# A change to a kernel

A Trainium2 kernel in raw Bass. Each change is traced through the code before it is run; then its result is given, and at the end why.

## The inputs

From the reference program:

~~~python
D_MODEL = 1024
BATCH = 1
SEQ = 512
DEPTH = 1
DEC_BATCH = 1
DEC_SEQ = 512
PAST_LEN = 128
GRID_W = 64
EPS = 1e-6
SSD_HEAD_DIM = 64
D_INNER = D_MODEL // 2
SSD_HEADS = D_INNER // SSD_HEAD_DIM
SSD_GROUPS = 2
SSD_STATE = 64
SSD_CHUNK = 128
CONV_W = 4
CONV_LEFT = (CONV_W - 1) // 2
CONV_CH = D_INNER + 2 * SSD_GROUPS * SSD_STATE
DT_MIN = 0.001
DT_MAX = 0.1
NA_HEADS = 4
NA_HEAD_DIM = D_MODEL // 16
NA_WIDTH = NA_HEADS * NA_HEAD_DIM
NA_MAX_KH = 8
NA_KW = 16
POOL_WINDOWS = (2, 4, 8, 16)
POOL_GROUPS = 4
POOL_WIDTH = D_MODEL - D_INNER - NA_WIDTH
POOL_GROUP_DIM = POOL_WIDTH // POOL_GROUPS
D_MIX = D_INNER + NA_WIDTH + POOL_WIDTH
D_IN = D_INNER + CONV_CH + 2 * SSD_HEADS + 3 * NA_WIDTH + POOL_WIDTH
SPLIT_POINTS = (D_INNER, D_INNER + CONV_CH, D_INNER + CONV_CH + 2 * SSD_HEADS, D_INNER + CONV_CH + 2 * SSD_HEADS + NA_WIDTH, D_INNER + CONV_CH + 2 * SSD_HEADS + 2 * NA_WIDTH, D_INNER + CONV_CH + 2 * SSD_HEADS + 3 * NA_WIDTH)
N_MEM = 256
~~~

The reference program's inputs, by name, type and shape:

~~~text
x_prompt: float32 [1, 512, 1024]
x_sample: float32 [1, 512, 1024]
mem_prompt: float32 [1, 256, 1024]
mem_sample: float32 [1, 256, 1024]
norm_mix: float32 [1, 1024]
w_in: float32 [1, 1024, 2320]
conv_w: float32 [1, 4, 768]
conv_b: float32 [1, 768]
dt_bias: float32 [1, 2, 8]
a_log: float32 [1, 2, 8]
d_skip: float32 [1, 8]
ssd_norm: float32 [1, 512]
na_q_norm: float32 [1, 64]
na_k_norm: float32 [1, 64]
na_rpb: float32 [1, 4, 15, 31]
pool_w: float32 [1, 4, 64, 64]
pool_scale: float32 [1, 256]
w_out: float32 [1, 1024, 1024]
norm_xa: float32 [1, 1024]
norm_mem: float32 [1, 1024]
w_xq: float32 [1, 1024, 512]
w_xkv: float32 [1, 1024, 1024]
xq_norm: float32 [1, 128]
xk_norm: float32 [1, 128]
w_xo: float32 [1, 512, 1024]
norm_ffn: float32 [1, 1024]
w_router_group: float32 [1, 1024, 4]
b_router_group: float32 [1, 4]
w_router_expert: float32 [1, 1024, 32]
b_router_expert: float32 [1, 32]
w_e_gate: float32 [1, 32, 1024, 256]
w_e_up: float32 [1, 32, 1024, 256]
w_e_down: float32 [1, 32, 256, 1024]
~~~

## The kernel

This version passes the check below. Parts that the changes do not touch are left out, as marked.

~~~python
from contextlib import ExitStack
import concourse.bass as bass
import numpy as np
from concourse import mybir
F32 = mybir.dt.float32
F32R = mybir.dt.float32r
F16 = mybir.dt.float16
BF16 = mybir.dt.bfloat16
I32 = mybir.dt.int32
U32 = mybir.dt.uint32
ALU = mybir.AluOpType
ACT = mybir.ActivationFunctionType
AX_X = mybir.AxisListType.X
P = 128
D = 1024
KT = D // P
SEQS = 2
T = 512
TPS = T // P
NT = SEQS * TPS
EPS = 1e-6
NEG = -1e30
SSD_H, SSD_P, SSD_G, SSD_N = 8, 64, 2, 64
D_INNER = SSD_H * SSD_P
CONV_W = 4
GRID_W, ROWS = 64, 8
NA_H, NA_D, NA_KW = 4, 64, 16
RPB_R, RPB_C = 15, 31
POOL_D = 64
OFF_Z, OFF_XBC, OFF_DT = 0, 512, 1280
OFF_Q, OFF_V, OFF_U = 1296, 1808, 2064
N_MEM, XA_H, XA_D = 256, 4, 128
NG, EPG, NE = 4, 8, 32
DE = 256
NO = (2 * NT * P - 1) // P
NL = 8 + NE
U_QK, U_V, U_BCU, U_XS, U_Z = range(5)
U_MK, U_MV, U_OUT0, U_OUT1, U_XQ, U_XO = range(10, 16)
N_RAW = 2
LIMIT = 229344
N_BANKS = 8
N_FIRST = 2
N_CONST = 8
N_INIT = 8
N_RPOOL = 5
ROUND = 2.0 ** 23
def timeline():
    tl = []
    def mixed(main, *others):
        for group in spread(main, *others):
            tl.extend(group)
    def spread(main, *others):
        n, out = len(main), []
        for i, step in enumerate(main):
            out.append(list(step if isinstance(step, list) else [step]))
            for o in others:
                for x in o[len(o) * i // n:len(o) * (i + 1) // n]:
                    out[-1] += x if isinstance(x, list) else [x]
        return out
    def quarters(u):
        return [("w", u, q) for q in range(4)]
# ... lines 62 to 78 left out
        z, norm, h_t = [("z", "z", i) for i in tiles], [("norm", st, i) for i in nxt], [("hT", st, i) for i in nxt]
# ... lines 80 to 96 left out
    for i in range(-2, NT + 2):
        def on(j, *steps):
            return list(steps) if 0 <= j < NT else []
# ... lines 100 to 105 left out
        tl += on(i, ("xav", i))
        tl += on(i + 1, ("xs1", i + 1))
        tl += on(i + 2, ("hn1", "xq", i + 2), ("hn2", "xq", i + 2))
        tl += on(i - 2, ("rank", i - 2), ("slots", i - 2))
        if i == -1:
            tl.append(("norm", "xa", 2))
        if i < 0:
            tl += quarters(U_XO)[2 * i + 4:2 * i + 6]
        tl += on(i - 1, ("norm", "ffn", i - 1))
        tl += on(i, ("xo", i))
        tl += on(i - 1, ("hT", "ffn", i - 1), ("router", i - 1))
    return tl + [("place",)]
def lagged(st, tiles):
    out = []
    for i in tiles:
        out.append([("hn1", st, i)] + ([("hn3", st, i - 1)] if i > tiles[0] else []) + [("hn2", st, i)])
    return out + [[("hn3", st, tiles[-1])]]
def ssd_groups(s):
    dec, y, out = ([(kind, s, c) for c in range(TPS)] for kind in ("sdec", "sy", "sout"))
    back = [[("sback", s, 1), dec[0]]]
    return back + [[y[0]], [dec[1], out[0]], [y[1]], [dec[2], out[1]], [y[2]], [dec[3], out[2]], [y[3]], [out[3]]]
def bank_uses(step):
    kind = step[0]
# ... lines 129 to 157 left out
UNIT_OF = {"qk": U_QK, "z": U_Z, "mk": U_MK, "mv": U_MV, "xq": U_XQ}
class Plan:
    def __init__(self):
        self.tl = timeline()
        self.place = {}
        self.nth = {}
# ... lines 164 to 193 left out
        kind = step[0]
# ... lines 195 to 210 left out
    def unit_last(self, u):
        if u < 10:
            s, k = divmod(u, 5)
            t = s * TPS + TPS - 1
            return {U_QK: ("hn1", "qk", t), U_V: ("vc", s, 1), U_BCU: ("u", s, 1), U_XS: ("conv", s, 3),
                    U_Z: ("z", "z", t)}[k]
        return {U_MK: ("hn1", "mk", 3), U_MV: ("mv", "mv", 3), U_OUT0: ("out", "out", NT - 1, 0),
                U_OUT1: ("out", "out", NT - 1, 1), U_XQ: ("hn1", "xq", NT - 1), U_XO: ("xo", NT - 1)}[u]
    def ht_last(self, use):
        st, i = use[1], use[2]
        return {"mix": ("z", "z", i), "mem": ("mv", "mv", i), "out": ("out", "out", i, 1), "xa": ("hn1", "xq", i)}[st]
def encoder_layer(nc, dram, out):
    plan = Plan()
    TL = plan.tl
    ctx = ExitStack()
    with ctx:
        def sem(name):
            return ctx.enter_context(nc.semaphore(name))
        psum = ExitStack()
        bank = [psum.enter_context(nc.psum_tensor(f"bank{b}", [P, 512], F32)) for b in range(N_BANKS)]
        psum.close()
        xg_ps = ctx.enter_context(nc.psum_tensor("xg_ps", [P, 1024], F32))
        gu_ps = [ctx.enter_context(nc.psum_tensor(f"gu_ps{i}", [P, 512], F32)) for i in range(2)]
        hb_ps = ctx.enter_context(nc.psum_tensor("hb_ps", [P, 512], F32))
        r_ps = ctx.enter_context(nc.psum_tensor("r_ps", [P, 512], F32))
        y_ps = ctx.enter_context(nc.psum_tensor("y_ps", [P, 1024], F32))
        mix_dram = nc.dram_tensor("mix_scratch", (NT, P, KT, P), F32).ap()
        z_dram = nc.dram_tensor("gate_scratch", (NT, P, D_INNER), F32).ap()
        hn_dram = nc.dram_tensor("ffn_rows", (NT * P, D), F32).ap()
        px_dram = nc.dram_tensor("partial_rows", (NT * P, D), F32).ap()
# ... lines 241 to 243 left out
        def sb(name, shape, dt=F32):
            t = stk.enter_context(nc.sbuf_tensor(name, shape, dt))
            at[name] = nc.sbuf_base - int(np.prod(shape[1:])) * 4
            return t
        x_sb = sb("x_sb", [P, NT, D])
# ... lines 249 to 252 left out
        def carve(*shape):
            n = int(np.prod(shape))
            v = xfree[:, taken[0]:taken[0] + n]
            taken[0] += n
            assert taken[0] <= NT * D
            if len(shape) == 2:
                v = v.rearrange("p (a b) -> p a b", a=shape[0])
            elif len(shape) == 3:
                v = v.rearrange("p (a b c) -> p a b c", a=shape[0], b=shape[1])
            return v
# ... lines 263 to 308 left out
        def sm(name, shape, dt=F32):
            return mix_stack.enter_context(nc.sbuf_tensor(name, shape, dt))
# ... lines 311 to 378 left out
        NORMED = {"mix": (xn, gain), "mem": (xn, gain), "xa": (xn, gain), "ffn": (xn_ffn, gain_ffn)}
        def se(name, shape, base, off=0, dt=F32):
            return nc.alloc_sbuf_tensor_at(name, shape, dt, offset=at[base] + off)
# ... lines 382 to 384 left out
        N_EW = len(places)
        eraw = [se(f"eraw{i}", [P, 2048], b, o) for i, (b, o) in enumerate(places)]
        elo = [se(f"elo{i}", [P, 2048], b, o, F32R) for i, (b, o) in enumerate(places)]
        ghi = [se(f"ghi{i}", [P, 2, 4, DE], "x_sb", 2 * K4 * i, F32R) for i in range(3)]
# ... lines 389 to 391 left out
        xg = [se("xg0", [P, D], "Wl1", 2 * K4), se("xg1", [P, D], "Wl1", 3 * K4), se("xg2", [P, D], "xn", 4 * K4)]
        pg = [se(f"pg{i}", [P, D], "xn", K4 * i) for i in range(4)]
        small = [at["xkT"] + 6 * K4]
        def sw(name, shape, dt=F32):
            t = nc.alloc_sbuf_tensor_at(name, shape, dt, offset=small[0])
            small[0] += -(-int(np.prod(shape[1:])) * 4 // 32) * 32
            assert small[0] <= at["router_b"]
            return t
# ... lines 400 to 433 left out
        csum_done = sem("csum_done")
        slots_done = sem("slots_done")
        ids_done = sem("ids_done")
        g_in = sem("g_in")
        g_exp = sem("g_exp")
        vals_done = sem("vals_done")
        vals_full = sem("vals_full")
        meta_done = sem("meta_done")
        count_done = sem("count_done")
        x_st = sem("x_st")
        eraw_ld = [sem(f"eraw_ld{i}") for i in range(N_EW)]
        ghi_done = sem("ghi_done")
        dhi_done = sem("dhi_done")
        glo_done = sem("glo_done")
        first_low = sem("first_low")
        dlo_v = sem("dlo_v")
        g_used = sem("g_used")
        d_used = sem("d_used")
        zeroed = sem("zeroed")
        xg_ld = [sem(f"xg_ld{i}") for i in range(3)]
        pg_ld = [sem(f"pg_ld{i}") for i in range(4)]
        xg_full = sem("xg_full")
        xg_high = sem("xg_high")
        xg_low = sem("xg_low")
# ... lines 458 to 474 left out
        def expert(n):
            return n % NG * EPG + n // NG
        def piece(n, j):
            return (3 * n + j) % N_EW, (3 * n + j) // N_EW
        def fill(n, j):
            k, turn = piece(n, j)
            two = sum(x % 3 < 2 for x in range(k, 3 * n + j + 1, N_EW))
            return eraw_ld[k], 16 * (turn + 1 + two)
        def further(eng, body, first=None):
            eng.wait_ge(count_done, 1)
            count = eng.value_load(ovi[0:1, NO:NO + 1], min_val=0, max_val=NO)
            with eng.If(count > 0):
                if first is not None:
                    first()
                with eng.Fori(0, NO) as b:
                    with eng.If(b < count):
                        body(b)
# ... lines 492 to 498 left out
        xn_done = sem("xn_done")
# ... lines 500 to 547 left out
        def pb(step, j=0):
            return bank[plan.place[step, j] % N_BANKS]
        def wait_full(eng, step, j=0):
            n = plan.place[step, j]
            eng.wait_ge(full[n % N_BANKS], n // N_BANKS + 1)
        def wait_released(eng, step, j=0):
            own = plan.own_release(step, j)
            if own:
                eng.wait_ge(named[own[0]], own[1])
            else:
                n = plan.place[step, j]
                eng.wait_ge(free[n % N_BANKS], plan.free_no[step, j])
        def take(pe, step, j=0):
            n = plan.place[step, j]
            if n >= N_BANKS:
                wait_released(pe, *plan.use_at[n - N_BANKS])
            return bank[n % N_BANKS]
        def is_full(step, j=0):
            return full[plan.place[step, j] % N_BANKS]
        def is_free(step, j=0):
            return free[plan.place[step, j] % N_BANKS]
        def raw_of(step):
            return raw[plan.raw_no[step] % N_RAW]
        def wait_raw(eng, step):
            r = plan.raw_no[step]
            eng.wait_ge(raw_full[r % N_RAW], 32 * (r // N_RAW + 1))
        def ht_cols(step):
            i = plan.ht_no[step] % TPS
            return slice(i * P, (i + 1) * P)
        def unit_w(u):
            return Wh[u % 2], Wl[u % 2]
        def nth(*step):
            return plan.nth[step]
# ... lines 581 to 583 left out
        def softmax_step(s, m):
            return ("xs1", m) if s == 2 else ("na1", s, m)
        def sm_no(s, m):
            return softmaxes.index(softmax_step(s, m))
        def xw_no(s, backward, c):
            return 6 * s + (TPS - 1 - c if backward else TPS - 1 + c)
        def second_step(k):
            x = softmaxes[k]
            return ("xs2", x[1]) if x[0] == "xs1" else ("na2",) + x[1:]
        def prob_banks(x):
            return bank_uses(x)
        def wait_transposed(eng, k):
            if k:
                x = second_step(k - 1)
                for half in range(prob_banks(x)):
                    wait_full(eng, x, half)
        conv_steps = [x for x in TL if x[0] == "conv"]
        uses_u = [x[1:] for x in TL if x[0] == "u"]
        def decayed(pool, s, dr, c, per_head, heads):
            if dr:
                if (s, c) != (0, TPS - 1):
                    prev = ("sback", s, c + 1) if c < TPS - 1 else ("sy", s - 1, TPS - 2)
                    wait_full(pool, prev, 3 if prev[0] == "sy" else 0)
            else:
                prev = ("sy", s, c - 1) if c else ("sback", s, 1)
                wait_full(pool, prev, 3 if prev[0] == "sy" else 0)
            pool.tensor_tensor(heads(xw[:, :]), heads(xs[:, c, :]), per_head(wst[:, dr, c, :], SSD_P), ALU.mult)\
                .then_inc(xw_done, 1)
        def wait_na_pool(eng):
            eng.wait_ge(nao_st[SEQS - 1], 16 * 2)
            eng.wait_ge(po_st[SEQS - 1], 16 * 2)
        def wait_mixed(eng):
            eng.wait_ge(ssd_st[SEQS - 1], 16 * TPS)
            eng.wait_ge(nao_st[SEQS - 1], 16 * 2)
            eng.wait_ge(po_st[SEQS - 1], 16 * 2)
        chunks = [(s, c) for s in range(SEQS) for c in range(TPS)]
        def before(kind, step):
            return sum(x[0] == kind for x in TL[:TL.index(step)])
        HN_GROUPS = {"qk": (8, 64), "mk": (4, 128), "xq": (4, 128)}
        STEP_UNIT = {"qk": U_QK, "z": U_Z}
        def unit_for(st, i):
            if st in STEP_UNIT:
                return 5 * (i // TPS) + STEP_UNIT[st]
            return UNIT_OF[st]
        HT_STAGE = {"qk": "mix", "z": "mix", "mk": "mem", "mv": "mem", "xq": "xa"}
        def col_range(u):
            if u < 10:
                return {U_QK: ("w_in", OFF_Q, 512), U_V: ("w_in", OFF_V, 256), U_XS: ("w_in", OFF_XBC, 512),
                        U_Z: ("w_in", OFF_Z, 512)}[u % 5]
            return {U_MK: ("w_xkv", 0, 512), U_MV: ("w_xkv", 512, 512), U_OUT0: ("w_out", 0, 512),
                    U_OUT1: ("w_out", 512, 512), U_XQ: ("w_xq", 0, 512)}[u]
        block = ctx.enter_context(nc.Block())
        @block.sync
        def _(sp):
            def released_raw(r):
                step = plan.raws[r]
                if step[0] == "w":
                    sp.wait_ge(w_low, 1 + nth(*step))
                elif step[0] == "norm":
                    sp.wait_ge(xn_done, 1 + nth(*step))
                else:
                    sp.wait_ge(low, 2 * plan.ht_no[step] + 2)
# ... lines 646 to 728 left out
            def more_first():
                sp.wait_ge(o_v, 1)
                sp.wait_ge(g_used, 2 * NE)
            def more(b):
                e = sp.value_load(ovi[0:1, bass.ds(b, 1)], min_val=0, max_val=NE - 1)
                sp.wait_ge(d_used, b + NE)
                for j in range(3):
                    load_piece(e, j, j, f_ld[j])
            further(sp, more, more_first)
        @block.tensor
        def _(pe):
            def three(dst, ah, al, bh, bl, first, last):
                pe.matmul(dst, ah, bh, start=first, stop=False)
                pe.matmul(dst, ah, bl, start=False, stop=False)
                return pe.matmul(dst, al, bh, start=False, stop=last)
            def wait_ht(st, i):
                step = ("mixT", st, i) if st == "out" else ("hT", st, i)
                pe.wait_ge(low, 2 * plan.ht_no[step] + 2)
                return ht_cols(step)
            def wait_unit(u):
                pe.wait_ge(w_low, 1 + nth("w", u, 3))
            def tokens_by_weights(step, st, i, n=512):
                c = wait_ht(HT_STAGE[st], i)
                u = unit_for(st, i)
                wait_unit(u)
                wh, wl = unit_w(u)
                b = take(pe, step)
                for k in range(KT):
                    last = three(b[:, 0:n], hTh[:, k, c], hTl[:, k, c], wh[:, k * 512:k * 512 + n],
                                 wl[:, k * 512:k * 512 + n], k == 0, k == KT - 1)
                last.then_inc(is_full(step), 1)
            def channels_by_tokens(step, s, u, c0, m=P):
                wait_ht("mix", s * TPS + TPS - 1)
                wait_unit(u)
                wh, wl = unit_w(u)
                b = take(pe, step)
                for k in range(KT):
                    w = slice(k * 512 + c0, k * 512 + c0 + m)
                    last = three(b[0:m, :], wh[:, w], wl[:, w], hTh[:, k, :], hTl[:, k, :], k == 0, k == KT - 1)
                last.then_inc(is_full(step), 1)
            pe.wait_ge(first_ld, 16 * N_FIRST)
            for step in TL:
# ... lines 771 to 1021 left out
                elif kind == "router":
                    i = step[1]
                    pe.wait_ge(router_ld, 64)
                    for half in range(2):
                        wait_released(pe, ("hT", "ffn", i), half)
                    pe.wait_ge(r_pool, N_RPOOL)
                    b = take(pe, step)
# ... lines 1029 to 1048 left out
            def turn_rows(n):
                pe.wait_ge(xg_ld[n % 3], 16 * (n // 3 + 1))
                if n:
                    pe.wait_ge(xg_low, 2 * n)
                for k in range(KT):
                    ins = pe.transpose(xg_ps[:, k * P:(k + 1) * P], xg[n % 3][:, k:D:KT], ident[:, :])
                    if k % 4 == 3:
                        ins.then_inc(xg_full, 1)
            def gate_up(n):
                pe.wait_ge(xg_low, 2 * n + 2)
                if n > 1:
                    pe.wait_ge(hb_done, n - 1)
                for j in range(2):
                    g = 2 * n + j
                    if g:
                        pe.wait_ge(glo_done, g)
                    else:
                        pe.wait_ge(first_low, 1)
                    hi, lo = ghi[g % 3], elo[piece(n, j)[0]][:, :].rearrange("p (a k n) -> p a k n", a=2, k=4)
                    for kk in range(4):
                        k = 4 * j + kk
                        last = three(gu_ps[n % 2][:, :].rearrange("p (a n) -> p a n", a=2), xgH[n % 2][:, k, :],
                                     xgL[n % 2][:, k, :], hi[:, :, kk, :], lo[:, :, kk, :], k == 0, k == KT - 1)
                    last.then_inc(g_used, 1)
            def turn_hidden(n):
                pe.wait_ge(hb_done, n + 1)
                if n:
                    pe.wait_ge(hb_low, n)
                for k in range(2):
                    last = pe.transpose(hb_ps[:, k * P:(k + 1) * P], ehb[:, k:DE:2], ident[:, :])
                last.then_inc(hb_full, 1)
            def down(n):
                pe.wait_ge(hb_low, n + 1)
                pe.wait_ge(dlo_v, n + 1)
                if n:
                    pe.wait_ge(ey_done, n)
                lo = elo[piece(n, 2)[0]][:, :].rearrange("p (k n) -> p k n", k=2)
                for half in range(2):
                    c = slice(half * 512, half * 512 + 512)
                    for k in range(2):
                        last = three(y_ps[:, c], hbH[:, k, :], hbL[:, k, :], dhi[n % 2][:, k, c], lo[:, k, c], k == 0,
                                     k == 1)
                last.then_inc(d_used, 1)
# ... lines 1092 to 1107 left out
            def more_first():
                pe.wait_ge(o_v, 1)
                pe.wait_ge(meta_done, 1)
                for j in range(2 * NT):
                    last = pe.matmul(r_ps[:, 0:4 * (NO + 1)].rearrange("p (a b) -> p a b", a=4), oneh_p[:, j, :],
                                     idv3[:, j, :, :], start=j == 0, stop=j == 2 * NT - 1)
                last.then_inc(o_pe, 1)
                pe.wait_ge(hb_done, NE)
                pe.wait_ge(ey_done, NE)
# ... lines 1117 to 1142 left out
        def _(act):
            chain = [0]
            def link(ins):
                chain[0] += 1
                ins.then_inc(a_chain, 1)
                act.wait_ge(a_chain, chain[0])
            n = [0]
            def load(dst, src):
                act.dma_start(dst, src).then_inc(first_ld if n[0] < N_FIRST else const_ld, 16)
                n[0] += 1
            def row(ap, count, offset=0):
                return bass.AP(ap.tensor, offset, [[0, P], [1, count]])
# ... lines 1155 to 1158 left out
            load(rows[:, :], row(dram["l_rows"], 40))
            load(pw_sb[:, :, :], dram["pool_w"][0].rearrange("(m g) c d -> (g c) m d", g=2))
            load(p_inv[:, :, :], dram["c_inv"])
            load(bias_in[:, :, :, :, :], dram["l_bias_in"])
            load(bias_ed[:, :, :, :, :], dram["l_bias_ed"])
            load(mask, dram["c_mask"])
            assert n[0] == N_FIRST + N_CONST
            def copy(dst, src, **kw):
                return act.activation(dst, src, ACT.Copy, **kw)
            for step in TL:
                kind = step[0]
                if kind == "init":
                    act.wait_ge(const_ld, 16 * N_CONST)
                    act.activation(a_row[:, :], a_row[:, :], ACT.Exp).then_inc(init_a, 1)
                elif kind == "w":
                    u, q = step[1], step[2]
                    wait_raw(act, step)
                    if u >= 2:
                        prev = plan.unit_last(u - 2)
                        wait_full(act, prev, bank_uses(prev) - 1)
                    wh, _wl = unit_w(u)
                    src, dst = raw_of(step), wh
                    if u < 10 and u % 5 == U_V:
                        copy(wh[:, q * 1024:(q + 1) * 1024].rearrange("p (k n) -> p k n", k=2)[:, :, 0:272],
                             src[:, :].rearrange("p (k n) -> p k n", k=2)[:, :, 0:272]).then_inc(w_high, 1)
                    else:
                        copy(wh[:, q * 1024:(q + 1) * 1024], src[:, :]).then_inc(w_high, 1)
                elif kind == "norm":
                    st, i = step[1], step[2]
                    k = nth(*step)
                    if k and not (st == "ffn" and i == 0):
                        wait_full(act, [x for x in transposed if (x[1] == "ffn") == (st == "ffn")
                                        and TL.index(x) < TL.index(step)][-1], 1)
                    if st == "ffn" and i:
# ... lines 1193 to 1195 left out
                        src = raw_of(step)[:, :]
                    else:
                        if st == "xa":
                            act.wait_ge(x1, 1 + max(nth("out", "out", i, half) for half in range(2)))
                        else:
                            act.wait_ge(x2, 2 * i + 2)
                        src = x_sb[:, i, :]
                    act.activation(NORMED[st][0][:, :], src, ACT.Square, accum_out=ssq[:, k:k + 1]).then_inc(sq_done, 1)
                    if st == "ffn":
                        act.dma_start(px_dram[i * P:(i + 1) * P, :], x_sb[:, i, :]).then_inc(x_st, 16)
                elif kind == "hT" and step[1] == "ffn":
                    i = step[2]
                    for half in range(2):
                        wait_full(act, step, half)
                        if i and half == 0:
                            wait_full(act, ("router", i - 1))
                        copy(hf[:, 4 * half:4 * half + 4, :], pb(step, half)[:, :].rearrange("p (a b) -> p a b", a=4))\
                            .then_inc(is_free(step, half), 1)
                elif kind in ("hT", "mixT"):
# ... lines 1215 to 1243 left out
                elif kind == "dtp":
                    wait_full(act, step)
                    if step[1]:
                        act.wait_ge(conv_out, 1 + nth("conv", step[1] - 1, 3))
                    copy(cth[0:16, :], pb(step)[0:16, :]).then_inc(is_free(step), 1)
                elif kind == "dtt":
                    wait_full(act, step)
                    if step[1]:
                        act.wait_ge(dt_v, 4 * step[1])
                    copy(dtr[:, :, :].rearrange("p c h -> p (c h)"), pb(step)[:, 0:64]).then_inc(is_free(step), 1)
                elif kind == "vt":
                    s, m = step[1], step[2]
# ... lines 1256 to 1260 left out
                elif kind == "mv":
                    wait_full(act, step)
                    wait_na_pool(act)
                    copy(xv[:, step[2], :], pb(step)[:, :]).then_inc(is_free(step), 1)
                elif kind == "conv":
                    k = nth(*step)
# ... lines 1267 to 1270 left out
                elif kind == "convT":
                    s, m = step[1], step[2]
                    if m <= 4:
# ... lines 1274 to 1280 left out
                        dst = xs[:, :, m * P:(m + 1) * P] if m < 4 else btm[:, :, :]
                        copy(dst, src).then_inc(is_free(step), 1)
                elif kind == "u":
                    wait_full(act, step)
# ... lines 1285 to 1287 left out
                    else:
                        act.wait_ge(init_p, 2)
                    copy(up[:, 8:T + 8], pb(step)[:, :]).then_inc(is_free(step), 1)
                elif kind == "z":
                    k = nth(*step)
# ... lines 1293 to 1342 left out
                elif kind == "xav":
                    wait_full(act, step)
                    if step[1]:
                        wait_full(act, ("xo", step[1] - 1), 1)
                    copy(oTh[:, :], pb(step)[:, :]).then_inc(o_high, 1)
            def rows_high(n):
                if n > 1:
                    act.wait_ge(g_used, 2 * n - 2)
                for half in range(2):
                    act.wait_ge(xg_full, 2 * n + half + 1)
                    copy(xgH[n % 2][:, 4 * half:4 * half + 4, :],
                         xg_ps[:, half * 512:half * 512 + 512].rearrange("p (a b) -> p a b", a=4)).then_inc(xg_high, 1)
            def gate_high(n, j):
                g = 2 * n + j
                act.wait_ge(*fill(n, j))
                if g > 2:
                    act.wait_ge(g_used, g - 2)
                copy(ghi[g % 3][:, :, :, :].rearrange("p a k n -> p (a k n)"), eraw[piece(n, j)[0]][:, :])\
                    .then_inc(ghi_done, 1)
            def down_high(n):
                act.wait_ge(*fill(n, 2))
                if n > 1:
                    act.wait_ge(d_used, n - 1)
                copy(dhi[n % 2][:, :, :].rearrange("p k n -> p (k n)"), eraw[piece(n, 2)[0]][:, :]).then_inc(dhi_done, 1)
            def hidden_tanh(n):
                act.wait_ge(g_used, 2 * n + 2)
                if n:
                    act.wait_ge(hb_done, n)
                act.activation(eth[:, :], gu_ps[n % 2][:, 0:DE], ACT.Tanh, scale=0.5).then_inc(th_done, 1)
            def hidden_high(n):
                act.wait_ge(hb_full, n + 1)
                if n:
                    act.wait_ge(d_used, n)
                copy(hbH[:, :, :], hb_ps[:, 0:2 * P].rearrange("p (a b) -> p a b", a=2)).then_inc(hb_high, 1)
            act.wait_ge(x_st, 16 * NT)
            act.wait_ge(xn_done, 1 + nth("norm", "ffn", NT - 1))
            gate_high(0, 0)
            gate_high(0, 1)
            down_high(0)
            act.wait_ge(ids_done, 1)
            act.wait_ge(g_in, 1)
            act.activation(r_g[:, :, :], r_g[:, :, :], ACT.Exp)
            act.activation(r_t[:, 1, :], r_t[:, 0, :], ACT.Exp).then_inc(g_exp, 1)
            rows_high(0)
            gate_high(1, 0)
            hidden_tanh(0)
# ... lines 1389 to 1401 left out
            def more_first():
                act.wait_ge(g_used, 2 * NE)
                act.wait_ge(hb_low, NE)
            def more(b):
# ... lines 1406 to 1409 left out
                act.wait_ge(f_ld[2], 16 * b + 16)
                copy(dhi[0][:, :, :].rearrange("p k n -> p (k n)"), eraw[2][:, :]).then_inc(f_a, 1)
                act.wait_ge(f_pe, 3 * b + 1)
                copy(xgH[0][:, :, :].rearrange("p a b -> p (a b)"), xg_ps[:, :]).then_inc(f_a, 1)
                act.wait_ge(f_pe, 3 * b + 2)
                act.activation(eth[:, :], gu_ps[0][:, 0:DE], ACT.Tanh, scale=0.5).then_inc(f_a, 1)
                act.wait_ge(f_pe, 3 * b + 3)
                copy(hbH[:, :, :], hb_ps[:, 0:2 * P].rearrange("p (a b) -> p a b", a=2)).then_inc(f_a, 1)
            further(act, more, more_first)
        @block.vector
        def _(dve):
            chain = [0]
            def link(ins):
                chain[0] += 1
                ins.then_inc(s_chain, 1)
                dve.wait_ge(s_chain, chain[0])
            tt, ts, stt = dve.tensor_tensor, dve.tensor_scalar, dve.scalar_tensor_tensor
            dve.wait_ge(first_ld, 16 * N_FIRST)
            def derive_constants():
                dve.wait_ge(const_ld, 16 * N_CONST)
                dve.tensor_copy(tri_r[:, :, :], tri_in).then_inc(init, 1)
                ts(ones_r[:, :], ident[:, :], 0.0, 1.0, ALU.mult, ALU.add).then_inc(init, 1)
                ts(g_na[:, 0:1], g_na[:, 0:1], NA_D ** -0.5, None, ALU.mult).then_inc(init, 1)
                ts(g_xa[:, 0:1], g_xa[:, 0:1], XA_D ** -0.5, None, ALU.mult).then_inc(init, 1)
                ts(cwh[:, :, :], cw[:, :, :], 0.5, None, ALU.mult).then_inc(init, 1)
                ts(cbh[:, :], cb[:, :], 0.5, None, ALU.mult).then_inc(init, 1)
                tt(bias_in[:, :, :, :, :].rearrange("p a b r c -> p (a b r) c"),
                   bias_in[:, :, :, :, :].rearrange("p a b r c -> p (a b r) c"),
                   mask.unsqueeze(1).to_broadcast([P, 4 * ROWS, 32]), ALU.add).then_inc(init, 1)
                dve.wait_ge(init_a, 1)
                ts(a_row[:, :], a_row[:, :], -1.0, None, ALU.mult).then_inc(init, 1)
                dve.wait_ge(init, N_INIT)
                dve.wait_ge(init_p, 2)
            def per_head(v, n):
                return v.unsqueeze(2).to_broadcast([v.shape[0], v.shape[1], n])
            def heads(v, h):
                return v.rearrange("p (h d) -> p h d", h=h)
            def normalise(step):
                w = 256 if step[0] == "xs1" or step[2] < 3 else P
                if step[0] == "xs1":
                    wait_released(dve, step, 1)
                else:
                    dve.wait_ge(exp_done, 1 + nth(*step))
                link(dve.reciprocal(prs[:, :], psm[:, :]))
                tt(prob[:, :, 0:w], prob[:, :, 0:w], per_head(prs[:, :], w), ALU.mult).then_inc(prob_done, 1)
            for step in TL:
                kind = step[0]
                if kind == "init":
                    derive_constants()
                elif kind == "w":
                    u, q = step[1], step[2]
                    dve.wait_ge(w_high, 1 + nth(*step))
                    wh, wl = unit_w(u)
                    cols = slice(q * 1024, (q + 1) * 1024)
                    src, h, lo = raw_of(step)[:, :], wh[:, cols].bitcast(F32), wl[:, cols]
                    if u < 10 and u % 5 == U_V:
                        src, h, lo = (x.rearrange("p (k n) -> p k n", k=2)[:, :, 0:272] for x in (src, h, lo))
                    tt(lo, src, h, ALU.subtract).then_inc(w_low, 1)
                elif kind == "norm":
                    st, i = step[1], step[2]
# ... lines 1470 to 1474 left out
                    to, g = NORMED[st]
                    stt(to[:, :], src, rs[:, k:k + 1], g[:, :], ALU.mult, ALU.mult).then_inc(xn_done, 1)
                elif kind == "mixT" or kind == "hT" and step[1] != "ffn":
                    k = plan.ht_no[step]
                    c = ht_cols(step)
                    for half in range(2):
# ... lines 1481 to 1483 left out
                        tt(hTl[:, f, c], src.rearrange("p (a b) -> p a b", a=4), hTh[:, f, c].bitcast(F32),
                           ALU.subtract).then_inc(low, 1)
                elif kind == "hn1":
                    k = nth(*step)
# ... lines 1488 to 1559 left out
                elif kind == "dtv":
# ... lines 1561 to 1569 left out
                    link(dve.tensor_copy(laH[:, :, :], la[:, :, :]))
                    tt(laL[:, :, :], la[:, :, :], laH[:, :, :].bitcast(F32), ALU.subtract).then_inc(dt_v, 1)
                elif kind == "dt":
                    k = nth(*step)
# ... lines 1574 to 1724 left out
                elif kind == "xav":
                    dve.wait_ge(o_high, step[1] + 1)
                    tt(oTl[:, :], pb(step)[:, :], oTh[:, :].bitcast(F32), ALU.subtract).then_inc(o_low, 1)
                elif kind == "out":
                    i, half = step[2:]
                    wait_full(dve, step)
                    dve.wait_ge(x_ld[i // TPS], 16 * TPS)
                    r = slice(512 * half, 512 * half + 512)
                    tt(x_sb[:, i, r], x_sb[:, i, r], pb(step)[:, :], ALU.add).then_inc(x1, 1)
                elif kind == "xo":
                    i = step[1]
                    for half in range(2):
                        wait_full(dve, step, half)
                        r = slice(512 * half, 512 * half + 512)
                        tt(x_sb[:, i, r], x_sb[:, i, r], pb(step, half)[:, :], ALU.add).then_inc(x2, 1)
                elif kind == "router":
                    i = step[1]
# ... lines 1742 to 1787 left out
            def over(v, n):
                return v.unsqueeze(2).to_broadcast([P, v.shape[1], n])
            def along(v, n):
                return v.unsqueeze(1).to_broadcast([P, n, v.shape[1]])
            wait_released(dve, ("place",))
            tt(r_g[:, :, :], logits[:, :, 0:NG], gm8[:, :, 0:1].to_broadcast([P, NT, NG]), ALU.subtract)
            tt(r_t[:, 0, :], em8[:, :, 1], em8[:, :, 0], ALU.subtract).then_inc(g_in, 1)
            def rows_low(n):
                for half in range(2):
                    dve.wait_ge(xg_high, 2 * n + half + 1)
                    f = slice(4 * half, 4 * half + 4)
                    tt(xgL[n % 2][:, f, :], xg_ps[:, half * 512:half * 512 + 512].rearrange("p (a b) -> p a b", a=4),
                       xgH[n % 2][:, f, :].bitcast(F32), ALU.subtract).then_inc(xg_low, 1)
            def gate_low(n, j):
                g = 2 * n + j
                k = piece(n, j)[0]
                dve.wait_ge(ghi_done, g + 1)
                tt(elo[k][:, :], eraw[k][:, :], ghi[g % 3][:, :, :, :].rearrange("p a k n -> p (a k n)").bitcast(F32),
                   ALU.subtract).then_inc(glo_done, 1)
            def down_low(n):
                k = piece(n, 2)[0]
                dve.wait_ge(dhi_done, n + 1)
                tt(elo[k][:, :], eraw[k][:, :], dhi[n % 2][:, :, :].rearrange("p k n -> p (k n)").bitcast(F32),
                   ALU.subtract).then_inc(dlo_v, 1)
            def hidden(n):
                dve.wait_ge(th_done, n + 1)
                if n:
                    dve.wait_ge(hb_full, n)
                b = gu_ps[n % 2]
                stt(ehb[:, :], eth[:, :], 1.0, b[:, 0:DE], ALU.add, ALU.mult).then_inc(hb_part, 1)
                dve.wait_ge(hb_part, n + 1)
                tt(ehb[:, :], ehb[:, :], b[:, DE:2 * DE], ALU.mult).then_inc(hb_done, 1)
            def hidden_low(n):
                dve.wait_ge(hb_high, n + 1)
                tt(hbL[:, :, :], hb_ps[:, 0:2 * P].rearrange("p (a b) -> p a b", a=2), hbH[:, :, :].bitcast(F32),
                   ALU.subtract).then_inc(hb_low, 1)
            def add_rows(n):
                e = expert(n)
                dve.wait_ge(d_used, n + 1)
                dve.wait_ge(pg_ld[n % 4], 16 * (n // 4 + 1))
                stt(pg[n % 4][:, :], y_ps[:, :], gate_s[:, e:e + 1], pg[n % 4][:, :], ALU.mult, ALU.add)\
                    .then_inc(ey_done, 1)
# ... lines 1830 to 1849 left out
            def slot_values():
                dve.wait_ge(vals_full, 1)
                link(dve.tensor_copy(r_w[:, :, :].rearrange("p a b -> p (a b)"), r_ps[:, 0:3 * NE]))
                link(tt(gate_s[:, :], r_w[:, 1, :], r_w[:, 2, :], ALU.add))
                stt(idf[:, :], r_w[:, 0, :], 5000.0, hrow[:, :], ALU.mult, ALU.add)
                link(ts(hrow2[:, :], hrow[:, :], float(T), 5000.0, ALU.is_lt, ALU.mult))
                link(stt(hrow2[:, :], hrow2[:, :], 5000.0 - T, hrow[:, :], ALU.add, ALU.add))
                stt(ids[:, :], r_w[:, 0, :], -5000.0, hrow2[:, :], ALU.mult, ALU.add)
                link(ts(hrow3[:, :], hrow[:, :], 5000.0, None, ALU.add))
                stt(idp[:, :], r_w[:, 0, :], -5000.0, hrow3[:, :], ALU.mult, ALU.add).then_inc(meta_done, 1)
            def whole_blocks(dst, src):
                link(ts(dst, src, 1.0 / P, 0.5 / P - 0.5, ALU.mult, ALU.add))
                link(ts(dst, dst, ROUND, None, ALU.add))
                link(ts(dst, dst, ROUND, 0.0, ALU.subtract, ALU.max))
            def counts():
                dve.memset(ov[:, 2, :], 1.0)
                link(ts(n_e[:, :], r_ps[:, 3 * NE:4 * NE], 1.0, None, ALU.subtract))
                whole_blocks(ov[:, 0, :], n_e[:, :])
                link(dve.tensor_tensor_scan(ov[:, 1, :], ov[:, 2, :], ov[:, 0, :], 0.0, ALU.mult, ALU.add))
                link(tt(ov[:, 3, :], ov[:, 1, :], ov[:, 0, :], ALU.subtract))
                dve.tensor_copy(ovi[:, NO:NO + 1], ov[:, 1, NE - 1:NE]).then_inc(count_done, 1)
# ... lines 1871 to 1935 left out
            def more(b):
# ... lines 1937 to 1944 left out
                tt(elo[2][:, :], eraw[2][:, :], dhi[0][:, :, :].rearrange("p k n -> p (k n)").bitcast(F32),
                   ALU.subtract).then_inc(f_v, 1)
                dve.wait_ge(f_a, 4 * b + 2)
                tt(xgL[0][:, :, :].rearrange("p a b -> p (a b)"), xg_ps[:, :],
                   xgH[0][:, :, :].rearrange("p a b -> p (a b)").bitcast(F32), ALU.subtract).then_inc(f_v, 1)
                dve.wait_ge(f_a, 4 * b + 3)
                stt(ehb[:, :], eth[:, :], 1.0, gu_ps[0][:, 0:DE], ALU.add, ALU.mult).then_inc(f_v, 1)
# ... lines 1952 to 1954 left out
                tt(hbL[:, :, :], hb_ps[:, 0:2 * P].rearrange("p (a b) -> p a b", a=2), hbH[:, :, :].bitcast(F32),
                   ALU.subtract).then_inc(f_v, 1)
                dve.wait_ge(d_used, b + NE + 1)
                stt(pg[0][:, :], y_ps[:, :], fgate[:, 0:1], pg[0][:, :], ALU.mult, ALU.add).then_inc(f_v, 1)
            further(dve, more, more_first)
        @block.gpsimd
        def _(pool):
            chain = [0]
            def link(ins):
                chain[0] += 1
                ins.then_inc(p_chain, 1)
                pool.wait_ge(p_chain, chain[0])
            def rsqrt(dst, tmp, src, scale, eps):
                link(pool.tensor_scalar(tmp, src, scale, eps, ALU.mult, ALU.add))
                return pool.tensor_tensor(dst, tmp, neghalf[:, 0:src.shape[1]], ALU.pow)
            def per_head(v, n):
                return v.unsqueeze(2).to_broadcast([v.shape[0], v.shape[1], n])
            def heads(v, h=SSD_H):
                return v.rearrange("p (h d) -> p h d", h=h)
# ... lines 1974 to 1979 left out
            for step in TL:
# ... lines 1981 to 1987 left out
                elif kind == "gain":
                    name = {"mem": "norm_mem", "xa": "norm_xa", "ffn": "norm_ffn"}[step[1]]
                    pool.wait_ge(xn_done, before("norm", step))
                    if step[1] == "ffn":
                        wait_mixed(pool)
# ... lines 1993 to 2010 left out
                elif kind == "hT" and step[1] == "ffn":
                    i = step[2]
                    pool.wait_ge(xn_done, 1 + nth("norm", "ffn", i))
                    pool.dma_start(hn_dram[i * P:(i + 1) * P, :], xn_ffn[:, :]).then_inc(hn_st, 16)
                elif kind == "hn1":
# ... lines 2016 to 2086 left out
                    wait_released(pool, step)
                    pool.dma_start(mix_dram[s * TPS + c, :, 0:4, :], y1[:, :].rearrange("p (a b) -> p a b", a=4)).then_inc(ssd_st[s], 16)
                elif kind == "nav" and step[2] == 3:
                    s = step[1]
                    wait_released(pool, step)
                    for pair in range(2):
                        pool.dma_start(mix_dram[s * TPS:(s + 1) * TPS, :, 4 + pair, :].rearrange("c p t -> p c t"),
                                       nao[:, pair, :].rearrange("p (c t) -> p c t", c=TPS)).then_inc(nao_st[s], 16)
            wait_full(pool, ("xo", NT - 1), 1)
            for t in (xg[0], xg[1], xg[2]) + tuple(pg):
                ins = pool.memset(t[:, :], 0.0)
            ins.then_inc(zeroed, 1)
            pool.wait_ge(zeroed, 1)
            pool.wait_ge(ghi_done, 1)
            k = piece(0, 0)[0]
            pool.tensor_tensor(elo[k][:, :], eraw[k][:, :], ghi[0][:, :, :, :].rearrange("p a k n -> p (a k n)").bitcast(F32),
                               ALU.subtract).then_inc(first_low, 1)
            last_row, last_half = pool.to_reg(NT * P - 1), pool.to_reg(T - 1)
            def fetch(to, table, idx, bound):
                return pool.indirect_dma_start(out=to, out_offset=None, in_=table,
                                               in_offset=bass.IndirectOffsetOnAxis(ap=idx, axis=0),
                                               bounds_check=bound, oob_is_err=False)
            def spread_rows(table, idx, frm, bound):
                return pool.indirect_dma_start(out=table, out_offset=bass.IndirectOffsetOnAxis(ap=idx, axis=0), in_=frm,
                                               in_offset=None, bounds_check=bound, oob_is_err=False)
            def gather_rows(n):
                e = expert(n)
                if n > 2:
                    pool.wait_ge(xg_full, 2 * n - 4)
                fetch(xg[n % 3][:, :], hn_dram, idh[:, e:e + 1], last_row).then_inc(xg_ld[n % 3], 16)
            def gather_sums(n):
                e = expert(n)
                if n > 3:
                    pool.wait_ge(out_st[n % 4], 48 * (n // 4))
                fetch(pg[n % 4][:, :], px_dram, idh[:, e:e + 1], last_row).then_inc(pg_ld[n % 4], 16)
            def store_rows(n):
                e = expert(n)
                pool.wait_ge(ey_done, n + 1)
                done, rows_ = out_st[n % 4], pg[n % 4][:, :]
                spread_rows(out[0][0], idp[:, e:e + 1], rows_, last_half).then_inc(done, 16)
                spread_rows(out[1][0], ids[:, e:e + 1], rows_, last_half).then_inc(done, 16)
                spread_rows(px_dram, idf[:, e:e + 1], rows_, last_row).then_inc(done, 16)
            pool.wait_ge(ids_done, 1)
            gather_rows(0)
            gather_rows(1)
            pool.wait_ge(x_st, 16 * NT)
            gather_sums(0)
            gather_rows(2)
            gather_sums(1)
            gather_rows(3)
            pool.wait_ge(meta_done, 1)
            for n in range(1, NE):
                if n > 1:
                    store_rows(n - 2)
                if n + 1 < NE:
# ... lines 2142 to 2148 left out
            def more_first():
                pool.wait_ge(o_v, 1)
                pool.tensor_tensor(anchor[:, :], token0[:, 0:1], token1[:, 0:1], ALU.add).then_inc(anchored, 1)
            def more(b):
                pool.wait_ge(f_id, b + 1)
                pool.wait_ge(anchored, 3 * b + 1)
                pool.tensor_tensor(anchor[:, :], token0[:, 0:1], token1[:, 0:1], ALU.add).then_inc(anchored, 1)
                fetch(xg[0][:, :], hn_dram, fid[0][:, 0:1], last_row).then_inc(f_row, 16)
                fetch(pg[0][:, :], px_dram, fid[0][:, 0:1], last_row).then_inc(f_row, 16)
                pool.wait_ge(f_v, 6 * b + 6)
                pool.wait_ge(anchored, 3 * b + 2)
                pool.tensor_tensor(anchor[:, :], token0[:, 0:1], token1[:, 0:1], ALU.add).then_inc(anchored, 1)
                spread_rows(out[0][0], fid[2][:, 0:1], pg[0][:, :], last_half).then_inc(out_st[0], 16)
                spread_rows(out[1][0], fid[3][:, 0:1], pg[0][:, :], last_half).then_inc(out_st[0], 16)
                spread_rows(px_dram, fid[1][:, 0:1], pg[0][:, :], last_row).then_inc(out_st[0], 16)
                pool.wait_ge(out_st[0], 48 * b + 48 * (NE // 4) + 48)
                pool.wait_ge(anchored, 3 * b + 3)
# ... lines 2166 to 2196 left out
_INS = ["x_prompt", "x_sample", "mem_prompt", "mem_sample", "norm_mix", "w_in", "conv_w", "conv_b", "dt_bias", "a_log",
# ... lines 2198 to 2200 left out
def kernel(**inputs):
# ... lines 2202 to 2209 left out
    for name, a in arrays.items():
        dram[name] = nc.dram_tensor(name, a.shape, mybir.dt.from_np(a.dtype), kind="ExternalInput").ap()
    outs = [nc.dram_tensor(n, (1, T, D), F32, kind="ExternalOutput").ap() for n in ("y_prompt", "y_sample")]
# ... lines 2213 to 2218 left out
~~~

## The check

Each version is built for the chip and then run in the instruction-level simulator with its race detector on. The run must end, and the outputs must be finite and agree with the reference within bounds. A version can fail by a data race, a semaphore race, a deadlock, NaN or inf, wrong values, a read of memory that it has not written, or a refusal by the build. The simulator fills memory that was never written with NaN and refuses most reads of bytes that still belong to an earlier tile. The race detector takes semaphore waits and drains, with what follows from them, as order. Queue order serves between TensorE's matmuls and transposes, except in the row-tile case below; on another engine it does not order a compute instruction's write after an earlier compute instruction's read, whatever the distance. It also counts as data races, when nothing orders them, two engines on one PSUM bank and 32-partition quadrant, reads included; two matmuls from different row tiles of one tiling mode into one bank and quadrant; and two Pool instructions in which different Q7 cores both read or both write the same 16 partitions, the cores being counted from each operand's start partition. A wait on an engine's compute instruction covers its earlier compute instructions. Most reads of SBUF or PSUM bytes last written under another tensor's name are refused, padding included.

## Change 1, to the kernel above

~~~diff
--- before.py
+++ after.py
@@ -112,6 +112,8 @@
         if i < 0:
             tl += quarters(U_XO)[2 * i + 4:2 * i + 6]
         tl += on(i - 1, ("norm", "ffn", i - 1))
+        if i == NT:
+            tl.append(("pre",))
         tl += on(i, ("xo", i))
         tl += on(i - 1, ("hT", "ffn", i - 1), ("router", i - 1))
     return tl + [("place",)]
@@ -440,12 +442,11 @@
         vals_full = sem("vals_full")
         meta_done = sem("meta_done")
         count_done = sem("count_done")
-        x_st = sem("x_st")
+        x_st = [sem(f"x_st{i}") for i in range(NT)]
         eraw_ld = [sem(f"eraw_ld{i}") for i in range(N_EW)]
         ghi_done = sem("ghi_done")
         dhi_done = sem("dhi_done")
         glo_done = sem("glo_done")
-        first_low = sem("first_low")
         dlo_v = sem("dlo_v")
         g_used = sem("g_used")
         d_used = sem("d_used")
@@ -1060,10 +1061,7 @@
                     pe.wait_ge(hb_done, n - 1)
                 for j in range(2):
                     g = 2 * n + j
-                    if g:
-                        pe.wait_ge(glo_done, g)
-                    else:
-                        pe.wait_ge(first_low, 1)
+                    pe.wait_ge(glo_done, g + 1)
                     hi, lo = ghi[g % 3], elo[piece(n, j)[0]][:, :].rearrange("p (a k n) -> p a k n", a=2, k=4)
                     for kk in range(4):
                         k = 4 * j + kk
@@ -1165,11 +1163,26 @@
             assert n[0] == N_FIRST + N_CONST
             def copy(dst, src, **kw):
                 return act.activation(dst, src, ACT.Copy, **kw)
+            def stored(i):
+                act.wait_ge(x_st[i], 16)
+                act.wait_ge(x_st[i + 1], 16)
+                act.wait_ge(xn_done, 1 + nth("norm", "ffn", i + 1))
+            def gate_high(n, j):
+                g = 2 * n + j
+                act.wait_ge(*fill(n, j))
+                if g > 2:
+                    act.wait_ge(g_used, g - 2)
+                else:
+                    stored(2 * g)
+                copy(ghi[g % 3][:, :, :, :].rearrange("p a k n -> p (a k n)"), eraw[piece(n, j)[0]][:, :])\
+                    .then_inc(ghi_done, 1)
             for step in TL:
                 kind = step[0]
                 if kind == "init":
                     act.wait_ge(const_ld, 16 * N_CONST)
                     act.activation(a_row[:, :], a_row[:, :], ACT.Exp).then_inc(init_a, 1)
+                elif kind == "pre":
+                    gate_high(0, 0)
                 elif kind == "w":
                     u, q = step[1], step[2]
                     wait_raw(act, step)
@@ -1202,7 +1215,7 @@
                         src = x_sb[:, i, :]
                     act.activation(NORMED[st][0][:, :], src, ACT.Square, accum_out=ssq[:, k:k + 1]).then_inc(sq_done, 1)
                     if st == "ffn":
-                        act.dma_start(px_dram[i * P:(i + 1) * P, :], x_sb[:, i, :]).then_inc(x_st, 16)
+                        act.dma_start(px_dram[i * P:(i + 1) * P, :], x_sb[:, i, :]).then_inc(x_st[i], 16)
                 elif kind == "hT" and step[1] == "ffn":
                     i = step[2]
                     for half in range(2):
@@ -1352,17 +1365,14 @@
                     act.wait_ge(xg_full, 2 * n + half + 1)
                     copy(xgH[n % 2][:, 4 * half:4 * half + 4, :],
                          xg_ps[:, half * 512:half * 512 + 512].rearrange("p (a b) -> p a b", a=4)).then_inc(xg_high, 1)
-            def gate_high(n, j):
-                g = 2 * n + j
-                act.wait_ge(*fill(n, j))
-                if g > 2:
-                    act.wait_ge(g_used, g - 2)
-                copy(ghi[g % 3][:, :, :, :].rearrange("p a k n -> p (a k n)"), eraw[piece(n, j)[0]][:, :])\
-                    .then_inc(ghi_done, 1)
             def down_high(n):
                 act.wait_ge(*fill(n, 2))
                 if n > 1:
                     act.wait_ge(d_used, n - 1)
+                elif n:
+                    wait_full(act, ("xo", NT - 1), 1)
+                else:
+                    stored(NT - 2)
                 copy(dhi[n % 2][:, :, :].rearrange("p k n -> p (k n)"), eraw[piece(n, 2)[0]][:, :]).then_inc(dhi_done, 1)
             def hidden_tanh(n):
                 act.wait_ge(g_used, 2 * n + 2)
@@ -1374,9 +1384,6 @@
                 if n:
                     act.wait_ge(d_used, n)
                 copy(hbH[:, :, :], hb_ps[:, 0:2 * P].rearrange("p (a b) -> p a b", a=2)).then_inc(hb_high, 1)
-            act.wait_ge(x_st, 16 * NT)
-            act.wait_ge(xn_done, 1 + nth("norm", "ffn", NT - 1))
-            gate_high(0, 0)
             gate_high(0, 1)
             down_high(0)
             act.wait_ge(ids_done, 1)
@@ -1452,10 +1459,18 @@
                     dve.wait_ge(exp_done, 1 + nth(*step))
                 link(dve.reciprocal(prs[:, :], psm[:, :]))
                 tt(prob[:, :, 0:w], prob[:, :, 0:w], per_head(prs[:, :], w), ALU.mult).then_inc(prob_done, 1)
+            def gate_low(n, j):
+                g = 2 * n + j
+                k = piece(n, j)[0]
+                dve.wait_ge(ghi_done, g + 1)
+                tt(elo[k][:, :], eraw[k][:, :], ghi[g % 3][:, :, :, :].rearrange("p a k n -> p (a k n)").bitcast(F32),
+                   ALU.subtract).then_inc(glo_done, 1)
             for step in TL:
                 kind = step[0]
                 if kind == "init":
                     derive_constants()
+                elif kind == "pre":
+                    gate_low(0, 0)
                 elif kind == "w":
                     u, q = step[1], step[2]
                     dve.wait_ge(w_high, 1 + nth(*step))
@@ -1798,12 +1813,6 @@
                     f = slice(4 * half, 4 * half + 4)
                     tt(xgL[n % 2][:, f, :], xg_ps[:, half * 512:half * 512 + 512].rearrange("p (a b) -> p a b", a=4),
                        xgH[n % 2][:, f, :].bitcast(F32), ALU.subtract).then_inc(xg_low, 1)
-            def gate_low(n, j):
-                g = 2 * n + j
-                k = piece(n, j)[0]
-                dve.wait_ge(ghi_done, g + 1)
-                tt(elo[k][:, :], eraw[k][:, :], ghi[g % 3][:, :, :, :].rearrange("p a k n -> p (a k n)").bitcast(F32),
-                   ALU.subtract).then_inc(glo_done, 1)
             def down_low(n):
                 k = piece(n, 2)[0]
                 dve.wait_ge(dhi_done, n + 1)
@@ -2093,14 +2102,10 @@
                         pool.dma_start(mix_dram[s * TPS:(s + 1) * TPS, :, 4 + pair, :].rearrange("c p t -> p c t"),
                                        nao[:, pair, :].rearrange("p (c t) -> p c t", c=TPS)).then_inc(nao_st[s], 16)
             wait_full(pool, ("xo", NT - 1), 1)
-            for t in (xg[0], xg[1], xg[2]) + tuple(pg):
+            for t in xg:
                 ins = pool.memset(t[:, :], 0.0)
             ins.then_inc(zeroed, 1)
             pool.wait_ge(zeroed, 1)
-            pool.wait_ge(ghi_done, 1)
-            k = piece(0, 0)[0]
-            pool.tensor_tensor(elo[k][:, :], eraw[k][:, :], ghi[0][:, :, :, :].rearrange("p a k n -> p (a k n)").bitcast(F32),
-                               ALU.subtract).then_inc(first_low, 1)
             last_row, last_half = pool.to_reg(NT * P - 1), pool.to_reg(T - 1)
             def fetch(to, table, idx, bound):
                 return pool.indirect_dma_start(out=to, out_offset=None, in_=table,
@@ -2129,7 +2134,12 @@
             pool.wait_ge(ids_done, 1)
             gather_rows(0)
             gather_rows(1)
-            pool.wait_ge(x_st, 16 * NT)
+            for t in pg:
+                ins = pool.memset(t[:, :], 0.0)
+            ins.then_inc(zeroed, 1)
+            pool.wait_ge(zeroed, 2)
+            for i in range(NT):
+                pool.wait_ge(x_st[i], 16)
             gather_sums(0)
             gather_rows(2)
             gather_sums(1)
~~~

### Trace

**Step 1. The hunks in order.**
- timeline: at `i == NT` (8) a step `("pre",)` is appended after `("norm", "ffn", 7)` and before `("hT", "ffn", 7)`.
- Semaphores: `x_st` becomes a list of 8, and `first_low` goes.
- PE `gate_up`: the wait becomes `glo_done, g + 1` for every g.
- ACT: `stored(i)` is new. `gate_high` moves up and gains a wait for g ≤ 2. "pre" runs `gate_high(0, 0)`.
- ACT norm: the px store increments `x_st[i]`.
- ACT `down_high`: n = 0 waits `stored(6)`, n = 1 waits for ("xo", 7). Three lines at the tail go.
- DVE: `gate_low` moves up, and "pre" runs `gate_low(0, 0)`.
- Pool: the early memset covers only `xg`. The wait on `ghi_done` and the Pool subtract go. `pg` is cleared after `gather_rows(1)`, `zeroed` reaches 2, and the x_st wait becomes eight waits.

**Step 2. Where "pre" stands.** At i = 8, `on(8, ("xo", 8))` is empty and `on(7, ("norm", "ffn", 7))` is not. The order is therefore xo 7 (at i = 7), norm ffn 7, pre, hT ffn 7, router 7, and then the ranks and place. The condition `i == NT` holds once, as the range runs from -2 to 9. A one-element tuple is safe in the printed branches, because `step[1]` and `step[2]` are read only after a kind matches. `bank_uses` and `__init__` are partly left out, so how they treat the new kind is not shown. Steps without a bank, such as "w", already pass through them.

**Step 3. Does ghi[0] overwrite live rows of x_sb?** `ghi[i]` sits at `2 * K4 * i` in x_sb and holds 2·4·256·4 = 8192 bytes. A row tile of x_sb is 4096 bytes, so ghi[0] covers tiles 0 and 1, ghi[1] covers 2 and 3, and ghi[2] covers 4 and 5.
- `stored(2 * g)` at g = 0 waits `x_st[0]`, `x_st[1]` and `xn_done` for norm ffn 1.
- The readers of tiles 0 and 1 are the px stores, the ACT Square, and the DVE `stt` that increments `xn_done`.
- The Square is an earlier read on ACT itself, and queue order does not order the write after it. Its `sq_done` leads through the rsqrt to the `stt`, so `xn_done` covers it.
- The writers (`out`, `xo`) are on DVE before that `stt`.

At g = 1 the wait is on 2 and 3, and at g = 2 (n = 1, j = 0) on 4 and 5. From g = 3 on, `g_used` at g - 2 guards the slot. Each buffer waits for exactly the tiles it covers.

**Step 4. dhi.** The placement of `dhi` is left out. `down_high(0)` waits tiles 6 and 7 plus the last norm's `xn_done`, which fits the remaining 8192 bytes of x_sb. `down_high(1)` adds the last xo's second bank. Before it on ACT, `stored(6)` already observed `xn_done` for ffn 7, which follows DVE's adds after xo 7. With `gate_high(0, 0)`, `gate_high(0, 1)`, `down_high(0)` and `gate_high(1, 0)` done, ACT has observed all eight stores. The deleted lines waited for the same things.

Does anything between lean on the deleted total wait? `rows_high(0)` comes before `gate_high(1, 0)`, when tiles 4 and 5 may still be unobserved. Where xgH lies is left out. Tiles 0 to 5 are taken by ghi, and the waits suggest dhi[0] takes 6 and 7, so no room in x_sb is visible for it. In addition ACT waits `ids_done` there, and xg data comes from gathers after that.

**Step 5. Can "pre" block?** ACT waits `fill(0, 0)`: k = 0, turn = 0, `two` = 1 from x = 0, so `eraw_ld[0]` ≥ 32, the value that the old tail waited for. The load is issued by SP in unseen lines. Would SP wait for something that ACT or DVE does after "pre"? Units 14 and 15 own Wh/Wl[0] and [1]. Set 0 is finished with xq 7, and xo 7 also precedes "pre". Only a place tied to hf or the router could close a cycle, and nothing printed shows one. The x_st and xn_done waits concern finished steps whose stores ACT issued earlier. DVE waits `ghi_done` 1, which ACT gives at its own "pre"; PE and Pool have no "pre" branch in the printed lines.

**Step 6. DVE's subtract.** It reads `eraw[0]` and `ghi[0]` and writes `elo[0]`, which shares eraw's bytes. ACT's read of eraw[0] ends before `ghi_done`, and the load is ordered through ACT's `eraw_ld` wait. Both reads use names under which the bytes were last written. A two-source SBUF `tensor_tensor` on VectorE has no 2-port mode by the Trainium skill's VectorE page, so the same-address overlap is elementwise, and both inputs start at partition 0.

**Step 7. The glo_done count.** The old code made DVE's first increment at g = 1, hence `glo_done, g`. With `gate_low(0, 0)` added, g = 0 gives 1, g = 1 gives 2, and g = 63 gives 64, against waits of 1, 2 and 64. Had the left-out tail already called `gate_low(0, 0)`, the old wait would have been one short at g = 1; that passing count shows it did not. All increments are from DVE, in order. The read of ghi[0] by PE is also covered, since `glo_done` follows `ghi_done`.

**Step 8. Pool.** `xg` is cleared, `zeroed` reaches 1, and Pool waits for it before any gather. After `gather_rows(1)` the four `pg` memsets run and the last one increments. The wait for 2 covers the earlier ones. Could a gather into pg come first? `gather_sums(0)` and all later ones stand after it. Could the two gathers in flight meet the memsets? xg[0] and xg[1] lie in Wl1 and pg in xn, so no bytes are shared. The old tenants of the xn bytes were done at the earlier point, which Pool still passes.

The lost `ghi_done` wait gave Pool knowledge of ACT's x_st and xn_done waits. px readiness is now taken directly by eight waits before `gather_sums(0)`. The hn rows were stored under `hn_st`, which ACT's tail never waited on, so that ordering is untouched. The memsets are full 128-partition writes, so each Q7 core stays on its own partitions.

**Step 9. Semaphores and names.** Seven more for x_st and one fewer for first_low is a net +6. The Trainium skill gives 256 per NeuronCore; the full total cannot be formed here. Each x_st[i] has one increment of 16 from one DMA, so no wait can be met by a mixture, unlike the old shared count. `copy`, `fill`, `piece`, `nth` and `tt` are defined before use. No printed line still uses `first_low` or x_st as a scalar. No SBUF or PSUM is added.

**Step 10. Weighing.** No fault was found. The riskiest new access is ACT's early write of ghi[0] into x_sb while later tiles are still being processed, closed by `stored(2 * g)`. The remaining doubt is the unseen SP load order, the unseen planner branches and the semaphore total. The forecast is that the version passes.

Verdict before the run: it passes the check (chance of passing: 84 in 100).

### Result

The version passed the check. It also gave the right result on a Trainium2 chip.

## Why change 1 passed

A near version produced NaN or inf:

~~~text
NonfiniteError: pg2_88 has 4320 nan elements, 3.2958984375%
~~~

From that version to this one:

~~~diff
--- before.py
+++ after.py
@@ -2135,4 +2135,8 @@
             gather_rows(0)
             gather_rows(1)
+            for t in pg:
+                ins = pool.memset(t[:, :], 0.0)
+            ins.then_inc(zeroed, 1)
+            pool.wait_ge(zeroed, 2)
             for i in range(NT):
                 pool.wait_ge(x_st[i], 16)
~~~

The easiest place to break was the clearing of `pg`. The change narrows Pool's early loop from `(xg[0], xg[1], xg[2]) + tuple(pg)` to `for t in xg`, so the four `pg` buffers are cleared only by the new loop after `gather_rows(1)`.

That clear is needed because `gather_sums` fetches with `bounds_check=bound, oob_is_err=False`. An index above `last_row` likely skips its row, and those rows of `pg` keep what they held. `add_rows` then reads all of `pg[n % 4]` in its `stt`.

The near version differs only by lacking the four lines `for t in pg` to `pool.wait_ge(zeroed, 2)`. Its message is about `pg2`: 4320 NaN of 128 × 1024 = 131072 elements, which is 3.2958984375%. By the check's stated rule, never-written memory holds NaN. 4320 is not a multiple of 1024, so the NaN are not only whole rows; which bytes they were is not printed.

In this version the last memset increments `zeroed`, Pool waits for 2, which covers the earlier memsets, and only then comes `gather_sums(0)`. All later fetches into `pg` follow on Pool. In the passing kernel the early seven-buffer memset did this. On a chip, unwritten bytes hold whatever was there before; the near version there is not run.

The trace in hindsight. Step 8 decided it: it puts all four `pg` memsets and the `zeroed` wait before `gather_sums(0)`. It never says why the clear matters, namely fetches that may skip rows, and step 10 ranks the `ghi[0]` write as riskier.

Two false steps. Step 2: "router 7, and then the ranks and place": `rank` 6 is added at i = 8 before norm ffn 7 and "pre"; only `rank` 7 and `slots` 7, at i = 9, follow. Step 9: "unlike the old shared count": both old waits on `x_st` were for `16 * NT`, the full total of the eight stores, which no mixture of unfinished stores can reach.

Steps 2, 4 and 5 rested on left-out lines for the planner, the places of `dhi` and `xgH` and the SP load order; step 8's remark that ACT's tail never waited on `hn_st` rests partly on left-out tail lines. The pass settles that these, and the semaphore total, did no harm.

To carry over. When a change moves or narrows a memset of buffers filled by indirect fetches with `oob_is_err=False`, check that every such buffer is still cleared, with a wait, before its first fetch, since rows that the fetch may skip are read too.
